# A change to a kernel

A Trainium2 kernel in Tile. Each change is traced through the code before it is run; then its result is given, and at the end why.

## The inputs

From the reference program:

~~~python
D_MODEL = 1024
BATCH = 1
SEQ = 256
DEPTH = 1
HEAD_DIM = 64
ROT_DIM = HEAD_DIM // 4
ROPE_THETA = 500000.0
NORM_EPS = 1e-6
NEG_INF = -1e30
BIG = 1e30
A_HEADS = 8
A_BLOCK = 256
A_TOPK = 3
A_QBLOCK = 64
B_HEADS = 8
B_KV_HEADS = 2
B_GROUP = B_HEADS // B_KV_HEADS
CMP_LEN = 32
CMP_STRIDE = 16
CMP_HIDDEN = 256
SLC_BLOCK = 64
SLC_TOPN = 16
WINDOW = 512
B_QBLOCK = 64
PEER_HEADS = 8
PEER_NKEYS = 128
PEER_N = PEER_NKEYS * PEER_NKEYS
PEER_QDIM = 256
PEER_HALF = PEER_QDIM // 2
PEER_TOPK = 16
PEER_CHUNK = 128
A_WIDTH = A_HEADS * HEAD_DIM
B_WIDTH = B_HEADS * HEAD_DIM
B_KV_WIDTH = B_KV_HEADS * HEAD_DIM
N_BRANCH = 2
IN_COLS = 3 * A_WIDTH + B_WIDTH + 6 * B_KV_WIDTH + 3 * B_HEADS + N_BRANCH * D_MODEL
DEPTH_2 = 2
CHUNK = 64
MEM_LEN = 256
SGU_BLOCK = 128
A_GROUPS = 4
A_WIDTH_2 = D_MODEL // 2
A_GROUP_DIM = A_WIDTH_2 // A_GROUPS
POOL_WINDOWS = (2, 4, 8, 16)
B_WIDTH_2 = D_MODEL // 2
B_GROUP_DIM = B_WIDTH_2 // len(POOL_WINDOWS)
C_WIDTH = D_MODEL
CONV_K = 3
def setup_inputs(seed=0):
    out = dict(first_inputs(seed))
    for name, value in second_inputs(seed + 1).items():
        if name != "x":
            out[name + "_2"] = value
    return out
def setup_inputs(seed=0):
    import zlib
    import numpy as np
    out = dict(_drawn_inputs(seed))
    spreads = {}
    factors = {'b_merge': 3.157,
     'a_q_g': 4.745,
     'a_k_g': 4.021,
     'b_q_g': 4.045,
     'b_kc_g': 6.275,
     'b_ks_g': 5.648,
     'b_kw_g': 5.597,
     'cmp_pos_k': 4.902,
     'cmp_k_b1': 8.0,
     'cmp_k_b2': 8.0,
     'cmp_v_b1': 5.91,
     'cmp_v_b2': 3.634,
     'sgu_ln_g_2': 7.22,
     'sgu_ln_b_2': 25.642,
     'sgu_b_2': 3.167,
     'ffn_conv_b_2': 8.0,
     'pool_scale_2': 3.466}
    for name, (base, spread) in spreads.items():
        noise = np.random.default_rng([zlib.crc32(name.encode()), seed]).standard_normal(out[name].shape)
        drawn = base * np.exp(spread * noise) if base else spread * noise
        out[name] = __import__('jax').numpy.asarray(drawn.astype(out[name].dtype))
    for name, factor in factors.items():
        out[name] = (out[name] * factor).astype(out[name].dtype)
    return out
~~~

## The kernel

This version passes the check below. Parts that the changes do not touch are left out, as marked.

~~~python
from contextlib import ExitStack, contextmanager
import numpy as np
import concourse.bass as bass
import concourse.tile as tile
from concourse import mybir
from concourse._compat import with_exitstack
F32 = mybir.dt.float32
F32R = mybir.dt.float32r
BF16 = mybir.dt.bfloat16
U32 = mybir.dt.uint32
AF = mybir.ActivationFunctionType
ALU = mybir.AluOpType
AX = mybir.AxisListType
PSUM = bass.MemoryType.PSUM
D = 1024
S = 256
NT = 2
KD = D // 128
HD = 64
FF = 2816
MF = FF // 128
ALPHA = (2 * 2) ** 0.25
BIG_NEG = -1e30
PN = 6
FS = 2
LOWEST = -3.0e38
SCALE = HD ** -0.5
# ... lines 28 to 34 stand in the diff
):
    SECTIONS[_name] = _pos
    _pos += _n
N_STREAM = _pos
# ... lines 39 to 45 stand in the diff
    _pos += _n
N_COLS = _pos
# ... lines 48 to 54 stand in the diff
):
    ROWS[_name] = (_pos, _n)
    _pos += _n
N_ROWS = _pos
CST = {}
_pos = 0
for _name, _n in (
    ("ident", 128), ("cmask", 256), ("iota", 128), ("iota16", 16),
    ("rcos", 32), ("rsin", 32), ("kmask", 32), ("kany", 2), ("bdmask", 8), ("sel", 128),
):
    CST[_name] = (_pos, _n)
    _pos += _n
N_CST = _pos
SMALL = {}
_pos = 0
for _name, _n in (
# ... lines 71 to 75 left out
def _shape_constants():
    c = np.zeros((128, N_CST), np.float32)
    def put(name, a):
        o, n = CST[name]
        c[:, o:o + n] = np.asarray(a, np.float32).reshape(128, n)
    p = np.arange(128)
    put("ident", np.eye(128))
    m = np.zeros((128, 256), np.float32)
    m[:, 128:] = np.where(p[None, :] <= p[:, None], 0.0, BIG_NEG)
    put("cmask", m)
    put("iota", np.broadcast_to(p, (128, 128)))
    put("iota16", np.broadcast_to(np.arange(16), (128, 16)))
# ... lines 88 to 90 left out
    put("rcos", np.concatenate([cos, cos], 1).reshape(NT, 128, 16).transpose(1, 0, 2))
    put("rsin", np.concatenate([-sin, sin], 1).reshape(NT, 128, 16).transpose(1, 0, 2))
    n = np.arange(16)
    tok = np.arange(S)
    ok = (n[None, :] < 15) & (16 * n[None, :] + 31 <= tok[:, None])
    put("kmask", np.where(ok, 0.0, BIG_NEG).reshape(NT, 128, 16).transpose(1, 0, 2))
    put("kany", ok.any(1).reshape(NT, 128).T)
    put("bdmask", (p[:, None] // 16 == np.arange(8)[None, :]) & (p[:, None] % 16 < 15))
    sel = np.zeros((128, 2, 64), np.float32)
    for lp in range(2):
        sel[2 * np.arange(64) + lp, lp, np.arange(64)] = 1.0
    put("sel", sel)
    s = np.arange(S)[:, None]
    t = np.arange(S)[None, :]
    band = np.zeros((4, S, S), np.float32)
    for g, w in enumerate((2, 4, 8, 16)):
        cnt = np.minimum(t + 1, w).astype(np.float32)
        band[g] = np.where((s <= t) & (s > t - w), np.float32(1) / cnt, 0).astype(np.float32)
        band[g] -= np.eye(S, dtype=np.float32)
    band = np.ascontiguousarray(band.reshape(4, NT, 128, S).transpose(2, 1, 0, 3))
    return c, band
def _layout(inp):
    g = {k: np.asarray(v) for k, v in inp.items()}
    st = np.empty((N_STREAM, 128, 1024), np.float32)
    def kn(w, n):
        k, cols = w.shape[0] // 128, w.shape[1] // n
        return w.reshape(k, 128, cols, n).transpose(2, 1, 0, 3)
    def put(name, tiles, at=0):
        tiles = tiles.reshape(-1, 128, 1024)
        o = SECTIONS[name] + at
        st[o:o + len(tiles)] = tiles
    def ts(w):
        k = w.shape[0] // 128
# ... lines 124 to 138 stand in the diff
    put("about", ts(g["ab_w_out_2"][0]))
    cin = kn(g["c_w_in_2"][0], 128).reshape(3, 8, 128, 8, 128).transpose(1, 0, 2, 3, 4)
    put("cin", cin)
    put("cout", ts(g["c_w_out_2"][0]))
    for l in range(2):
        put(f"xq{l}", kn(g["xa_wq_2"][l], 128))
        put(f"xk{l}", kn(g["xa_wkv_2"][l][:, :D], 128))
        put(f"xv{l}", ts(g["xa_wkv_2"][l][:, D:]))
        put(f"xo{l}", ts(g["xa_wo_2"][l]))
        fu = kn(g["ffn_w_up_2"][l], 128).reshape(2, MF, 128, KD, 128).transpose(1, 0, 2, 3, 4)
        put(f"fu{l}", fu)
        put(f"fd{l}", g["ffn_w_down_2"][l])
    cols = np.empty((128, N_COLS), np.float32)
    def col(name, a):
        o, n = COLS[name]
# ... lines 154 to 159 stand in the diff
    col("pscale", g["pool_scale_2"])
    col("cconv", g["c_conv_w_2"])
    for l in range(2):
        col(f"fconv{l}", g["ffn_conv_w_2"][l])
        col(f"fcb{l}", g["ffn_conv_b_2"][l])
    rows = np.empty((N_ROWS,), np.float32)
# ... lines 166 to 172 stand in the diff
    row("cvb2", g["cmp_v_b2"])
    row("sgug", g["sgu_ln_g_2"])
    row("sgub", g["sgu_ln_b_2"])
    for l in range(2):
        for a, b in (("mix", "mix"), ("xa", "xa"), ("ff", "ffn")):
            row(f"{a}g{l}", g[f"ln_{b}_g_2"][l])
            row(f"{a}b{l}", g[f"ln_{b}_b_2"][l])
    small = np.empty((128, N_SMALL), np.float32)
    def sm(name, a):
        o, n = SMALL[name]
        small[:, o:o + n] = a.reshape(128, n)
    for a in "kv":
        sm("pos" + a, g[f"cmp_pos_{a}"][0].reshape(16, 128).T)
        sm("cw2" + a, g[f"cmp_{a}_w2"][0].reshape(2, 128, 64).transpose(1, 0, 2))
    u = g["peer_u"][0].reshape(64, 2, 128, 8, 128).transpose(0, 4, 1, 3, 2)
    cst, band = _shape_constants()
    out = {
        "x": g["x"][0], "mem": g["mem_2"][0], "stream": st.reshape(N_STREAM // 2, 2, 128, 1024),
        "u": u, "v": g["peer_v"][0].reshape(64, 2, 128, 1024),
        "cols": cols, "rows": rows.reshape(1, N_ROWS), "small": small, "cst": cst, "band": band,
        "wkg": w[:, 2560:2840].reshape(2, 4, 128, 280).transpose(2, 0, 1, 3),
        "keys": np.concatenate([g["peer_k1"][0].T, g["peer_k2"][0].T], 1),
        "sgu": g["sgu_w_2"][0].transpose(2, 0, 1), "poolw": g["pool_w_2"][0].transpose(1, 0, 2),
    }
    return {k: np.ascontiguousarray(a) for k, a in out.items()}
IN_SHAPES = {
    "x": (S, D), "mem": (S, D), "stream": (N_STREAM // 2, 2, 128, 1024), "u": (64, 128, 2, 8, 128),
    "v": (64, 2, 128, 1024), "cols": (128, N_COLS), "rows": (1, N_ROWS), "small": (128, N_SMALL),
# ... lines 201 to 205 left out
class Side:
    def __init__(self, *gens):
        self.gens = list(gens)
    def add(self, *gens):
        self.gens.extend(gens)
# ... lines 211 to 220 left out
class Builder:
    STEP = 1
    def __init__(self, ctx, tc, ins, dbg=None):
# ... lines 224 to 230 left out
    def pool(self, name, bufs=1, ctx=None, **kw):
        return (ctx or self.ctx).enter_context(self.tc.tile_pool(name=name, bufs=bufs, **kw))
    def t(self, pool, shape, dt=F32, tag=None, bufs=None):
        self.n += 1
        kw = {}
        if tag is not None:
            kw["tag"] = tag
        if bufs is not None:
            kw["bufs"] = bufs
        return pool.tile(list(shape), dt, name=f"{tag or 't'}_{self.n}", **kw)
    def dbg(self, name, ap):
        if name in self.dbg_out:
            self.nc.sync.dma_start(self.dbg_out[name], ap)
    def ps(self, tag="t"):
        return self.t(self.psum, [128, 512], F32, tag=tag, bufs={"acc": 4, "f": 2, "t": 2}[tag])
    def split_into(self, hi, lo, src, scale=None, lo_engine=None):
        nc = self.nc
        if scale is None:
            nc.scalar.activation(hi, src, AF.Copy)
            (lo_engine or nc.vector).tensor_tensor(lo, src, hi, op=ALU.subtract)
        else:
            nc.scalar.activation(hi, src, AF.Copy, scale=scale)
            nc.vector.scalar_tensor_tensor(lo, src, scale, hi, op0=ALU.mult, op1=ALU.subtract)
    def split(self, pool, src, shape, tag, bufs=None, scale=None):
        hi = self.t(pool, shape, F32R, tag=tag + "h", bufs=bufs)
        lo = self.t(pool, shape, F32R, tag=tag + "l", bufs=bufs)
        self.split_into(hi, lo, src, scale)
        return hi, lo
    def mm3(self, out, lhs, rhs, start, stop, **kw):
        mm = self.nc.tensor.matmul
        mm(out, lhs[0], rhs[0], start=start, stop=False, **kw)
        mm(out, lhs[0], rhs[1], start=False, stop=False, **kw)
        mm(out, lhs[1], rhs[0], start=False, stop=stop, **kw)
# ... lines 264 to 270 left out
    def wsplit(self, src, shape=None, own=False):
        pool, tag, bufs = (self.lw, "z", 4) if own else (self.wpool, "w", 3)
# ... lines 273 to 281 left out
        self.split_into(hi, lo, src, lo_engine=eng)
# ... lines 283 to 286 left out
    def w(self, sec, i, shape, own=False):
        i += SECTIONS[sec]
        r = self.raw(("s", i // 2), self.ins["stream"][i // 2].rearrange("j p n -> p j n"))
        return self.wsplit(r[:, i % 2], shape, own)
    def row(self, pool, name, tag, bufs=None, part=None):
        o, k = ROWS[name]
        if part is not None:
            o, k = o + part.start, part.stop - part.start
        r = self.t(pool, [128, k], F32, tag=tag, bufs=bufs)
        self.nc.scalar.dma_start(r, self.ins["rows"][0:1, o:o + k].to_broadcast([128, k]))
        return r
    def col(self, name, i):
        o, _ = COLS[name]
        return self.cols[:, o + i:o + i + 1]
# ... lines 301 to 311 left out
    def transpose_split(self, src, hi, lo, n, t, scale=None, colgain=None, k0=0):
        nc = self.nc
        for c in range(0, n, 4):
            m = min(4, n - c)
            p = self.ps()
            pv = p.rearrange("p (a b) -> p a b", b=128)[:, :m]
            for j in range(m):
                nc.tensor.transpose(pv[:, j], src[:, (c + j) * 128:(c + j + 1) * 128], self.ident)
            dh = hi[:, k0 + c:k0 + c + m, t * 128:(t + 1) * 128]
            dl = lo[:, k0 + c:k0 + c + m, t * 128:(t + 1) * 128]
            if colgain is not None:
                o, _ = COLS[colgain]
                tmp = self.t(self.tmp, [128, 4, 128], F32, tag="tsplit", bufs=2)
                nc.vector.tensor_tensor(
                    tmp[:, :m], pv,
                    self.cols[:, o + c:o + c + m, None].to_broadcast([128, m, 128]), op=ALU.mult)
                pv = tmp[:, :m]
            self.split_into(dh, dl, pv, scale)
    def transpose(self, src, dst, n, t, k0=0, engine=None):
        nc = self.nc
        for c in range(0, n, 4):
            m = min(4, n - c)
            p = self.ps()
            pv = p.rearrange("p (a b) -> p a b", b=128)[:, :m]
            for j in range(m):
                nc.tensor.transpose(pv[:, j], src[:, (c + j) * 128:(c + j + 1) * 128], self.ident)
            self.copy(dst[:, k0 + c:k0 + c + m, t * 128:(t + 1) * 128], pv, engine)
    def copy(self, dst, src, engine=None):
        if engine is self.nc.vector:
            self.nc.vector.tensor_copy(dst, src)
        else:
            self.nc.scalar.activation(dst, src, AF.Copy)
    def new_xT(self):
        hi = self.t(self.xtp, [128, KD, S], F32R, tag="xTh")
        lo = self.t(self.xtp, [128, KD, S], F32R, tag="xTl")
        return hi, lo
    def gemm_tok_gen(self, ps, xT, sec, i0, nk, kx=0, kt=2, order=None):
        order = order or list(range(nk // kt))
        for i in order:
            w = self.w(sec, i0 + i, kt)
            for j in range(kt):
                for t in range(NT):
                    n = w[0].shape[2]
                    self.mm3(ps[t][:, :n],
                             [a[:, kx + i * kt + j, t * 128:(t + 1) * 128] for a in xT],
                             [a[:, j, :] for a in w],
                             i == order[0] and j == 0, i == order[-1] and j == kt - 1)
            yield
    def gemm_tok(self, *a, **kw):
        for _ in self.gemm_tok_gen(*a, **kw):
            pass
    def gemm_ln(self, yT, sec, ln):
        ps = [self.ps("acc") for _ in range(NT)]
# ... lines 365 to 367 left out
        ps = [self.ps("acc") for _ in range(NT)]
# ... lines 369 to 376 left out
    def gemm_feat(self, out, xT, w):
        for k in range(KD):
            self.mm3(out, [a[:, k, :] for a in w], [a[:, k, :] for a in xT], k == 0, k == KD - 1)
# ... lines 380 to 389 left out
    def ln_stats(self, pool, src, n, tag):
        nc = self.nc
        st = self.t(pool, [128, n // 512, 6], F32, tag=tag + "st")
# ... lines 393 to 398 left out
    def ln_apply(self, dst, src, mv, r, g, b, pool, n, tag):
        nc = self.nc
        for c in range(0, n, 512):
            tmp = self.t(pool, [128, 512], F32, tag=tag + "tm")
# ... lines 403 to 406 left out
class ResidualNorm:
    def __init__(self, K, x, name, layer, out=None):
        self.K, self.x, self.out = K, x, out
# ... lines 410 to 412 left out
        self.st = [None] * NT
        self.xT = None
    def part(self, t, c, ps):
        K, nc = self.K, self.K.nc
        if self.r[t] is None:
            self.r[t] = K.t(K.tmp, [128, D], F32, tag="lnr", bufs=2)
            self.st[t] = K.t(K.gb, [128, 2, 6], F32, tag="lnst", bufs=2)
        sl = slice(c * 512, (c + 1) * 512)
        nc.vector.scalar_tensor_tensor(self.r[t][:, sl], self.x[t][:, sl], ALPHA, ps,
                                       op0=ALU.mult, op1=ALU.add)
        nc.vector.bn_stats(self.st[t][:, c], self.r[t][:, sl])
    def finish(self, t):
        K, nc = self.K, self.K.nc
        if self.xT is None and self.out is None:
            self.xT = K.new_xT()
        mv = K.t(K.gb, [128, 2], F32, tag="lnmv", bufs=2)
        nc.vector.bn_aggr(mv, self.st[t].rearrange("p a b -> p (a b)"))
        rs = K.rsqrt(K.gb, mv[:, 1:2], 1, 1.0, 1e-5, "ln")
        y = self.x[t]
        for c in range(2):
            sl = slice(c * 512, (c + 1) * 512)
            K.ln_apply(y[:, sl], self.r[t][:, sl], mv, rs, self.g[:, sl], self.b[:, sl], K.gb, 512, "ln")
            if self.out is not None:
                K.nc.sync.dma_start(self.out[t * 128:(t + 1) * 128, sl], y[:, sl])
            else:
                K.transpose_split(y[:, sl], *self.xT, 4, t, k0=4 * c)
def attention_block(K, x):
    nc, tc = K.nc, K.tc
    with ExitStack() as ctx:
        K.tmp = K.pool("tmp1", 2, ctx)
        P = K.pool("p1", 1, ctx)
        c1 = ExitStack()
        P2 = K.pool("p1b", 2, c1)
        hT = K.new_xT()
        MARK('rms1')
        K.rms_T(K.tmp, x, "norm1", hT)
# ... lines 449 to 455 stand in the diff
        side = Side()
        def norm_rope(t, h0, n, gain):
            q = QK[t][:, h0:h0 + n]
            ms = K.t(P2, [128, n], F32, tag="qms")
            sq = K.t(P2, [128, 8, HD], F32, tag="qsq")[:, :n]
            nc.scalar.activation(sq, q, AF.Square)
            nc.vector.tensor_reduce(ms, sq, axis=AX.X, op=ALU.add)
            r = K.rsqrt(P2, ms, n, 1.0 / HD, 1e-6, f"qn{n}")
            yield
            nc.vector.tensor_tensor(q, q, r[:, :, None].to_broadcast([128, n, HD]), op=ALU.mult)
            if len(gain) == 1:
                nc.gpsimd.tensor_tensor(q, q, hg[:, gain[0]:gain[0] + 1, :].to_broadcast([128, n, HD]),
                                        op=ALU.mult)
            else:
                g4 = hg[:, gain[0]:gain[-1] + 1, None, :].to_broadcast([128, 2, n // 2, HD])
                nc.gpsimd.tensor_tensor(q.rearrange("p (a b) d -> p a b d", a=2),
# ... lines 472 to 476 left out
            nc.gpsimd.tensor_tensor(a, q[:, :, 0:16], cc.to_broadcast([128, n, 16]), op=ALU.mult)
            nc.gpsimd.tensor_tensor(b[:, :, 0:8], q[:, :, 8:16],
                                    ss[:, :, 0:8].to_broadcast([128, n, 8]), op=ALU.mult)
            nc.gpsimd.tensor_tensor(b[:, :, 8:16], q[:, :, 0:8],
                                    ss[:, :, 8:16].to_broadcast([128, n, 8]), op=ALU.mult)
            nc.gpsimd.tensor_tensor(q[:, :, 0:16], a, b, op=ALU.add)
            yield
            K.transpose(q.rearrange("p h d -> p (h d)"), QKT, n // 2, t, k0=h0 // 2)
            yield
        def compress(which, result):
# ... lines 487 to 490 left out
            pv = p[:, 0:256].rearrange("p (g s) -> p g s", g=2)
# ... lines 492 to 498 left out
            R = K.t(P2, [128, 16, 2, 16], F32, tag="cR")
            nc.gpsimd.memset(R, 0.0)
            o, _ = SMALL["pos" + which]
# ... lines 502 to 526 left out
            for m in range(2):
                nc.scalar.activation(hid[:, m], hv[:, m], AF.Gelu_apprx_tanh,
                                     bias=K.col(f"c{which}b1", m))
            o2, _ = SMALL["cw2" + which]
            w2 = K.small[:, o2:o2 + 128].rearrange("p (m d) -> p m d", m=2)
            b2 = K.row(P, f"c{which}b2", "cb2" + which)
            if which == "k":
# ... lines 534 to 540 left out
                nc.vector.tensor_tensor(kc[0:16], p2[0:16, 0:128].rearrange("p (g d) -> p g d", g=2),
                                        b2[0:16, None, :].to_broadcast([16, 2, HD]), op=ALU.add)
                yield
                ks = K.t(P2, [128, 2, HD], F32, tag="kcs")
                nc.vector.tensor_tensor(ks[0:16], kc[0:16], kc[0:16], op=ALU.mult)
                ms = K.t(P2, [128, 2], F32, tag="kcm")
                nc.vector.tensor_reduce(ms[0:16], ks[0:16], axis=AX.X, op=ALU.add)
                v = K.t(P2, [128, 2], F32, tag="kcv")
                nc.vector.tensor_scalar(v[0:16], ms[0:16], 1.0 / HD, 1e-6, op0=ALU.mult, op1=ALU.add)
                r = K.t(P2, [128, 2], F32, tag="kcr")
                nc.gpsimd.tensor_tensor(r[0:16], v[0:16], K.mhalf[0:16].to_broadcast([16, 2]), op=ALU.pow)
                yield
                nc.vector.tensor_tensor(kc[0:16], kc[0:16],
                                        r[0:16, :, None].to_broadcast([16, 2, HD]), op=ALU.mult)
                kg = K.row(P, "kcg", "kcg")
                nc.vector.tensor_tensor(kc[0:16], kc[0:16],
                                        kg[0:16, None, :].to_broadcast([16, 2, HD]), op=ALU.mult)
                yield
                p3 = K.ps()
                nc.tensor.transpose(p3[:, 0:16], kc[0:16].rearrange("p g d -> p (g d)"),
                                    K.ident[0:16, 0:16])
                kt = K.t(P, [128, 16], F32, tag="kcT")
                K.copy(kt, p3[:, 0:16])
                result.append(kt)
                yield
                return
            rep = K.t(P2, [128, 2, 2, 4, 16], F32, tag="crep", bufs=1)
            nc.vector.tensor_copy(
                rep, hid.rearrange("p m (g n) -> p m g n", g=2)[:, :, :, None, :].to_broadcast(
                    [128, 2, 2, 4, 16]))
            yield
            p2 = K.ps()
            for m in range(2):
                nc.tensor.matmul(p2[:, 0:64], rep[:, m].rearrange("p g r n -> p (g r n)"), w2[:, m],
# ... lines 575 to 584 stand in the diff
            for _ in K.gemm_tok_gen(ps, hT, "win", pos, 8, kt=kt):
                side.step(K.STEP)
            return ps
        MARK('qkv')
        kres, vres = [], []
        ps = gemm(0)
        for t in range(NT):
            nc.scalar.activation(BK[t], ps[t][:, 0:256], AF.Copy)
            nc.scalar.activation(QK[t][:, 24:26].rearrange("p h d -> p (h d)"), ps[t][:, 256:384], AF.Copy)
            VS[t] = K.t(P, [128, 128], F32, tag=f"vs{t}")
            K.copy(VS[t], ps[t][:, 384:512], nc.vector)
        side.add(compress("k", kres))
        ps = [K.ps("acc") for _ in range(NT)]
        raw = K.t(K.wpool, [128, 2, 1120], F32, tag="wraw", bufs=3)
        nc.sync.dma_start(raw, K.ins["wkg"])
        for i in range(2):
            w = [K.t(K.wpool, [128, 1120], F32R, tag=g, bufs=3) for g in ("whi", "wlo")]
            K.split_into(w[0], w[1], raw[:, i])
            w = [a.rearrange("p (k n) -> p k n", k=4) for a in w]
            for j in range(4):
                for t in range(NT):
                    K.mm3(ps[t][:, 0:280], [a[:, 4 * i + j, t * 128:(t + 1) * 128] for a in hT],
                          [a[:, j, :] for a in w], i + j == 0, i == 1 and j == 3)
            side.step(2)
        for t in range(NT):
            nc.scalar.activation(QK[t][:, 26:28].rearrange("p h d -> p (h d)"), ps[t][:, 0:128], AF.Copy)
            VW[t] = K.t(P, [128, 128], F32, tag=f"vw{t}")
            K.copy(VW[t], ps[t][:, 128:256], nc.vector)
            th = K.t(P2, [128, 24], F32, tag="th")
            nc.scalar.activation(th, ps[t][:, 256:280], AF.Tanh, scale=0.5)
            nc.vector.tensor_scalar(GB[t].rearrange("p h j -> p (h j)"), th, 0.5, 0.5,
                                    op0=ALU.mult, op1=ALU.add)
        side.add(compress("v", vres))
        side.add(*[norm_rope(t, 24, 4, (3, 4)) for t in range(NT)])
        for c in range(3):
            MARK(f'qkv{c}')
            ps = gemm(4 + 4 * c)
            for t in range(NT):
                src = ps[t].rearrange("p (h d) -> p h d", d=HD)
                dst = QK[t][:, 8 * c:8 * c + 8]
                if c == 2:
                    dst = dst.rearrange("p (i s) d -> p s i d", s=2)
                    src = src.rearrange("p (s i) d -> p s i d", s=2)
                nc.scalar.activation(dst, src, AF.Copy)
            side.add(*[norm_rope(t, 8 * c, 8, (c,)) for t in range(NT)])
        MARK('av')
        ps = gemm(16)
        for t in range(NT):
            VA[t] = K.t(P, [128, 512], F32, tag=f"va{t}")
            K.copy(VA[t], ps[t], nc.vector if t else None)
        side.drain()
        kcT, vbd = kres[0], vres[0]
# ... lines 637 to 676 stand in the diff
                        nc.tensor.matmul(pv[:, j], QKT[s * 64:(s + 1) * 64, q0 + i, t * 128:(t + 1) * 128],
                                         QKT[s * 64:(s + 1) * 64, k_of(i), 0:nkey],
                                         start=False, stop=True, skip_group_check=True)
                    mx = K.t(P2, [128, nh], F32, tag=f"mx{nh}")
                    nc.vector.tensor_reduce(mx, pv, axis=AX.X, op=ALU.max)
                    nb = K.t(P2, [128, nh], F32, tag=f"nb{nh}")
# ... lines 683 to 720 stand in the diff
        def compressed(t):
            st = {}
            def scores():
                mx = K.t(P2, [128, 8], F32, tag="cmx")
                e = K.t(P2, [128, 8, 16], F32, tag="ce")
                mk = K.kmask_bf.rearrange("p (t n) -> p t n", t=NT)[:, t, None, :]
                for s in range(2):
                    ps = K.ps("acc")
                    pv = ps[:, 0:64].rearrange("p (h n) -> p h n", n=16)
                    nc.tensor.matmul(pv, K.ident_bf, mk.to_broadcast([128, 4, 16]), start=True,
                                     stop=False, skip_group_check=True)
                    for i in range(4):
                        nc.tensor.matmul(pv[:, i], QKT[s * 64:(s + 1) * 64, 8 + i, t * 128:(t + 1) * 128],
                                         kcT[s * 64:(s + 1) * 64, :], start=False, stop=True,
                                         skip_group_check=True)
                    mxs = mx[:, 4 * s:4 * s + 4]
                    nc.vector.tensor_reduce(mxs, pv, axis=AX.X, op=ALU.max)
                    nc.vector.tensor_tensor(e[:, 4 * s:4 * s + 4], pv,
                                            mxs[:, :, None].to_broadcast([128, 4, 16]), op=ALU.subtract)
                nc.scalar.activation(e, e, AF.Exp, scale=SCALE)
                sums = K.t(P2, [128, 8], F32, tag="csum")
                nc.vector.tensor_reduce(sums, e, axis=AX.X, op=ALU.add)
                c = K.t(P2, [128, 8], F32, tag="ccf")
# ... lines 744 to 775 stand in the diff
            if i < n:
                stages[i][0]()
            if 1 <= i <= n:
                stages[i - 1][1]()
            if i >= 2:
# ... lines 781 to 812 stand in the diff
            K.gemm_tok(ps, mT, "wout", n * 4, 8)
            for t in range(NT):
                sl = slice(n * 512, (n + 1) * 512)
                nc.vector.tensor_tensor(x1[t][:, sl], x[t][:, sl], ps[t], op=ALU.add)
        K.dbg("x1a", x1[0])
        K.dbg("x1b", x1[1])
    return x1
def mem_transposed(K, pool, pool2, tag):
    nc = K.nc
    mT = (K.t(pool, [128, KD, S], F32R, tag="mTh"), K.t(pool, [128, KD, S], F32R, tag="mTl"))
    for t in range(NT):
        m = K.t(pool2, [128, D], F32, tag=tag)
        nc.sync.dma_start(m, K.ins["mem"][t * 128:(t + 1) * 128, :])
        K.transpose_split(m, mT[0], mT[1], KD, t)
    return mT
def mem_keys(K, pool2, mT, layer, tag, own=False):
    nc = K.nc
    for m in range(0, KD, 2):
        ps = K.ps(tag)
        v = ps.rearrange("p (j n) -> p j n", j=2)
        for j in range(2):
            K.gemm_feat(v[:, j], mT, K.w(f"xk{layer}", m + j, 8, own))
            if j == 0:
                yield
# ... lines 837 to 839 left out
        yield
def mem_values(K, pool2, mT, layer, tag):
    nc = K.nc
    for n in range(2):
        ps = [K.ps(tag) for _ in range(NT)]
        yield from K.gemm_tok_gen(ps, mT, f"xv{layer}", n * 4, 8)
# ... lines 846 to 850 left out
def peer_block(K, x1):
# ... lines 852 to 857 left out
    with ExitStack() as ctx:
        P = K.pool("p2", 1, ctx)
        P2 = K.pool("p2b", 2, ctx)
# ... lines 861 to 863 left out
        with ExitStack() as c2:
# ... lines 865 to 868 left out
            R = K.pool("p2r", 1, c2)
# ... lines 870 to 883 left out
            mT = mem_transposed(K, R, R, "mem")
# ... lines 885 to 922 left out
            for t in range(NT):
# ... lines 924 to 939 left out
                dv = K.t(R2, [128, 8, 16], F32, tag="dv")
# ... lines 941 to 943 left out
                sm = K.t(R2, [128, 8], F32, tag="gsm")
# ... lines 945 to 950 left out
                for j in range(2):
# ... lines 952 to 955 left out
                    for h0 in (0, 4):
                        eq = K.t(R, [128, 64, 16], F32, tag=f"eq{j}")
                        sl = slice(h0 * 16, h0 * 16 + 64)
# ... lines 959 to 967 left out
                pt = K.ps()
                for j in range(3):
                    nc.tensor.transpose(pt[:, j * 128:(j + 1) * 128], srcs[j], K.ident)
                sl = slice(t * 128, (t + 1) * 128)
# ... lines 972 to 983 left out
        def build_gates(half):
# ... lines 985 to 991 left out
            for t0 in range(0, S, 8):
                ps = K.ps()
                pv = ps.rearrange("p (t n) -> p t n", t=8)
# ... lines 995 to 1012 left out
        def expert_in(b):
            ps = K.ps("f")
            pv = ps.rearrange("p (j n) -> p j n", j=2)
# ... lines 1016 to 1023 left out
        acc = [[K.ps("acc") for _ in range(2)] for _ in range(NT)]
# ... lines 1025 to 1039 left out
        for _ in build_gates(0):
# ... lines 1041 to 1049 left out
        for _ in expert_in(AHEAD):
# ... lines 1051 to 1057 left out
        for t in range(NT):
            for n in range(2):
                sl = slice(n * 512, (n + 1) * 512)
# ... lines 1061 to 1064 left out
def mixer_ab(K, x, xT):
    nc = K.nc
    ln = ResidualNorm(K, x, "mix", 0)
    with ExitStack() as ctx:
        P = K.pool("ab", 1, ctx)
        P2 = K.pool("ab2", 2, ctx)
# ... lines 1071 to 1075 left out
        bd = K.t(P, [128, NT, 4, S], F32, tag="band")
# ... lines 1077 to 1079 left out
        yT = (K.t(P, [128, KD, S], F32R, tag="yTh"), K.t(P, [128, KD, S], F32R, tag="yTl"))
        U, V, XB = [], [], []
        for c in (1, 2, 0):
            ps = [K.ps("acc") for _ in range(NT)]
# ... lines 1084 to 1097 left out
            if c == 2:
                for g in range(4):
# ... lines 1100 to 1103 left out
                    pT = K.t(P2, [128, S], F32, tag="plT")
# ... lines 1105 to 1110 left out
        for t in range(NT):
# ... lines 1112 to 1116 left out
            for g in range(4):
                sl = slice(g * 128, (g + 1) * 128)
                nc.vector.scalar_tensor_tensor(ya[:, sl], ps[:, sl], K.col("sgub", g), U[t][:, sl],
                                               op0=ALU.add, op1=ALU.mult)
# ... lines 1121 to 1123 left out
def mixer_c(K, x, xT):
    nc = K.nc
    ln = ResidualNorm(K, x, "mix", 1)
    with ExitStack() as ctx:
        P = K.pool("mc", 1, ctx)
        P2 = K.pool("mc2", 2, ctx)
        yT = (K.t(P, [128, KD, S], F32R, tag="yTh"), K.t(P, [128, KD, S], F32R, tag="yTl"))
# ... lines 1131 to 1150 left out
def cross(K, x, xT, layer):
    nc = K.nc
    ln = ResidualNorm(K, x, "xa", layer)
    with ExitStack() as ctx:
        P = K.pool(f"xa{layer}", 1, ctx)
# ... lines 1156 to 1159 left out
        P2 = K.pool(f"xab{layer}", 2, ctx)
        qT = K.t(P, [128, KD, S], F32, tag="qT")
        yT = (K.t(P, [128, KD, S], F32R, tag="yTh"), K.t(P, [128, KD, S], F32R, tag="yTl"))
        sc = 1.0 / 16.0
        pT = {}
# ... lines 1165 to 1170 left out
        def probs(hp, t):
            if t == 0:
                pT[hp] = K.t(P2, [128, 4, S], F32, tag="pT")
            ps = K.ps("acc")
            pv = ps.rearrange("p (h n) -> p h n", h=2)
# ... lines 1176 to 1184 left out
            sums = K.t(P2, [128, 2], F32, tag="xsm")
            e = K.t(P2, [128, 2, S], F32, tag="xe", bufs=4)
            for hh in range(2):
                nc.scalar.activation(e[:, hh], pv[:, hh], AF.Exp, bias=nb[:, hh:hh + 1], scale=sc,
                                     accum_out=sums[:, hh:hh + 1])
            rs = K.t(P2, [128, 2], F32, tag="xrs")
# ... lines 1191 to 1217 left out
def ffn(K, x, xT, layer, out=None):
# ... lines 1219 to 1221 left out
    with ExitStack() as ctx:
        P2 = K.pool(f"ff{layer}", 2, ctx)
        acc = [[K.ps("acc") for _ in range(2)] for _ in range(NT)]
        def up(m):
# ... lines 1226 to 1264 left out
    K = Builder(ctx, tc, ins, dbg)
    K.cp = K.pool("cp")
    K.psum = K.pool("ps", 4, space=PSUM)
    K.xres = K.pool("xres", 2)
# ... lines 1269 to 1272 left out
    K.kv = [[K.t(dram, [128, 2 * D], F32, tag=f"kv{l}{j}") for j in range(2)] for l in range(2)]
    K.consts = K.t(K.cp, [128, N_CST], F32, tag="cst")
    nc.scalar.dma_start(K.consts, ins["cst"])
    K.cols = K.t(K.cp, [128, N_COLS], F32, tag="cols")
    nc.scalar.dma_start(K.cols, ins["cols"])
    K.small = K.t(K.cp, [128, N_SMALL], F32, tag="small")
    nc.scalar.dma_start(K.small, ins["small"])
    K.ident = K.cst("ident")
    K.mhalf = K.t(K.cp, [128, 1], F32, tag="mhalf")
    nc.vector.memset(K.mhalf, -0.5)
    K.wpool = K.pool("w", 3)
    K.xtp = K.pool("xt", 1)
    K.ident_bf = K.t(K.cp, [128, 128], BF16, tag="identb")
    nc.vector.tensor_copy(K.ident_bf, K.ident)
    K.cmask_bf = K.t(K.cp, [128, 256], BF16, tag="cmaskb")
    nc.vector.tensor_copy(K.cmask_bf, K.cst("cmask"))
    K.kmask_bf = K.t(K.cp, [128, 32], BF16, tag="kmaskb")
# ... lines 1290 to 1292 left out
    K.tmp = K.pool("tmp3", 2)
# ... lines 1294 to 1298 left out
    K.gb = K.pool("gb", 1)
    K.lw = K.pool("lw", 4)
    K.fill = Side(mem_keys(K, K.gb, mem_transposed(K, K.gb, K.tmp, "lnr"), 1, "f", own=True))
# ... lines 1302 to 1305 left out
        K.pool_next = PN
# ... lines 1307 to 1309 left out
        K.pool_next = PN
# ... lines 1311 to 1315 left out
        K.pool_next = PN
# ... lines 1317 to 1328 left out
~~~

## The check

Each version is built for the chip and then run in the instruction-level simulator with its race detector on. The run must end, and the outputs must be finite and agree with the reference within bounds. A version can fail by a data race, a semaphore race, a deadlock, NaN or inf, wrong values, a read of memory that it has not written, or a refusal by the build. The simulator fills memory that was never written with NaN and refuses most reads of bytes that still belong to an earlier tile. Tile gives a tile its slot at its first write; tiles of one tag take their slots in the order in which the code first writes them, while other ready work may be reordered; a deadlock over slots is found when the kernel is built.

## Change 1, to the kernel above

~~~diff
--- before.py
+++ after.py
@@ -28,7 +28,7 @@
 SECTIONS = {}
 _pos = 0
 for _name, _n in (
-    ("win", 36), ("cw1k", 4), ("cw1v", 4), ("up", 8), ("wout", 8), ("wq", 16),
+    ("win", 20), ("wmg", 16), ("cw1k", 4), ("cw1v", 4), ("up", 8), ("wout", 8), ("wq", 16),
     ("abin", 12), ("about", 8), ("cin", 24), ("cout", 8),
     ("xq0", 8), ("xk0", 8), ("xv0", 8), ("xo0", 8), ("fu0", 44), ("fd0", 22),
     ("xq1", 8), ("xk1", 8), ("xv1", 8), ("xo1", 8), ("fu1", 44), ("fd1", 22),
@@ -39,7 +39,7 @@
 COLS = {}
 _pos = 0
 for _name, _n in (
-    ("norm1", 8), ("norm2", 8), ("ckb1", 2), ("cvb1", 2), ("sgub", 4), ("pscale", 4),
+    ("norm1", 8), ("norm2", 8), ("ckb1", 2), ("bmerge", 16), ("cvb1", 2), ("sgub", 4), ("pscale", 4),
     ("cconv", 24), ("fconv0", 66), ("fconv1", 66), ("fcb0", 22), ("fcb1", 22),
 ):
     COLS[_name] = (_pos, _n)
@@ -48,7 +48,7 @@
 ROWS = {}
 _pos = 0
 for _name, _n in (
-    ("bmerge", 2048), ("hgain", 5 * 64), ("kcg", 64), ("ckb2", 64), ("cvb2", 64),
+    ("hgain", 5 * 64), ("kcg", 64), ("ckb2", 64), ("cvb2", 64),
     ("sgug", 512), ("sgub", 512),
     ("mixg0", 1024), ("mixb0", 1024), ("xag0", 1024), ("xab0", 1024), ("ffg0", 1024), ("ffb0", 1024),
     ("mixg1", 1024), ("mixb1", 1024), ("xag1", 1024), ("xab1", 1024), ("ffg1", 1024), ("ffb1", 1024),
@@ -124,15 +124,12 @@
         a = kn(w, 512)
         return a.reshape(a.shape[0], 128, k // 2, 2, 512).transpose(0, 2, 1, 3, 4)
     w = g["w_in"][0]
-    order = [2048, 0, 512, 1536, 1024, 2840, 3352, 3864, 4376]
-    at = 0
-    for c0 in order:
-        put("win", ts(w[:, c0:c0 + 512]), at)
-        at += 4
+    for i, c0 in enumerate((2048, 0, 512, 1536, 1024)):
+        put("win", ts(w[:, c0:c0 + 512]), 4 * i)
+    put("wmg", kn(w[:, 2840:], 128))
     for nm, key in (("cw1k", "cmp_k_w1"), ("cw1v", "cmp_v_w1")):
         put(nm, g[key][0].reshape(4, 4, 128, 256).transpose(0, 2, 1, 3))
-    ua, ub = ts(g["w_up_a"][0]), ts(g["w_up_b"][0])
-    put("up", np.concatenate([ua, ub], 1))
+    put("up", np.concatenate([kn(g["w_up_a"][0], 128), kn(g["w_up_b"][0], 128)], 2))
     put("wout", ts(g["w_out"][0]))
     put("wq", kn(g["peer_wq"][0], 128))
     put("abin", ts(g["ab_w_in_2"][0]))
@@ -154,6 +151,7 @@
         cols[:, o:o + n] = a.reshape(n, 128).T
     col("norm1", g["norm1_g"])
     col("norm2", g["norm2_g"])
+    col("bmerge", g["b_merge"])
     col("ckb1", g["cmp_k_b1"])
     col("cvb1", g["cmp_v_b1"])
     col("sgub", g["sgu_b_2"])
@@ -166,7 +164,6 @@
     def row(name, a):
         o, n = ROWS[name]
         rows[o:o + n] = a.reshape(n)
-    row("bmerge", g["b_merge"])
     row("hgain", np.concatenate([g[k][0] for k in ("a_q_g", "a_k_g", "b_q_g", "b_ks_g", "b_kw_g")]))
     row("kcg", g["b_kc_g"])
     row("ckb2", g["cmp_k_b2"])
@@ -449,7 +446,7 @@
         hg = K.row(P, "hgain", "hg").rearrange("p (h d) -> p h d", d=HD)
         QK = [K.t(P, [128, 28, HD], F32, tag=f"qk{t}") for t in range(NT)]
         BK = [K.t(P, [128, 256], F32, tag=f"bk{t}") for t in range(NT)]
-        TG = [K.t(P, [128, 2048], F32, tag=f"tg{t}") for t in range(NT)]
+        TG = K.t(P, [128, 16, S], F32, tag="tg")
         GB = [K.t(P, [128, 8, 3], F32, tag=f"gb{t}") for t in range(NT)]
         VA, VS, VW = ([None] * NT for _ in range(3))
         QKT = K.t(P, [128, 14, S], F32, tag="qkt")
@@ -575,10 +572,10 @@
                                  start=m == 0, stop=m == 1)
             vr = K.t(P2, [128, HD], F32, tag="vr")
             nc.vector.tensor_tensor(vr, p2[:, 0:64], b2, op=ALU.add)
-            bd = K.t(P2, [128, 8, HD], F32, tag="vbd", bufs=1)
+            bd = K.t(P, [128, 8, HD], F32, tag="vbd")
             nc.vector.tensor_tensor(bd, vr[:, None, :].to_broadcast([128, 8, HD]),
                                     K.cst("bdmask")[:, :, None].to_broadcast([128, 8, HD]), op=ALU.mult)
-            result.append(K.split(P, bd.rearrange("p h d -> p (h d)"), [128, 512], "vbds"))
+            result.append(bd.rearrange("p h d -> p (h d)"))
             yield
         def gemm(pos, n=4, kt=2, tag="acc"):
             ps = [K.ps(tag) for _ in range(NT)]
@@ -637,40 +634,43 @@
         K.dbg("qk0", QK[0])
         c1.close()
         P2 = K.pool("p1c", 2, ctx)
+        o, _ = COLS["bmerge"]
+        hb = K.t(P, [128, 16], F32, tag="hb")
+        nc.vector.tensor_scalar(hb, K.cols[:, o:o + 16], 0.5, None, op0=ALU.mult)
         def merge_gates():
-            for c in range(4):
-                ps = [K.ps("f") for _ in range(NT)]
-                yield from K.gemm_tok_gen(ps, hT, "win", 20 + 4 * c, 8)
-                bm = K.row(P2, "bmerge", "bm", part=slice(c * 512, (c + 1) * 512))
-                for t in range(NT):
-                    z = K.t(P2, [128, 512], F32, tag="z")
-                    nc.vector.tensor_tensor(z, ps[t], bm, op=ALU.add)
-                    nc.scalar.activation(TG[t][:, c * 512:(c + 1) * 512], z, AF.Tanh, scale=0.5)
+            for c in range(0, 16, 2):
+                ps = K.ps("f")
+                v = ps.rearrange("p (j n) -> p j n", j=2)
+                for j in range(2):
+                    K.gemm_feat(v[:, j], hT, K.w("wmg", c + j, 8))
+                    nc.scalar.activation(TG[:, c + j], v[:, j], AF.Tanh, scale=0.5, bias=hb[:, c + j:c + j + 1])
+                    yield
         side.add(merge_gates())
-        Y = [K.t(P, [128, D], F32, tag=f"qk{t}") for t in range(NT)]
-        def apply(out, coef, dst, accumulate):
-            ov = out.rearrange("p (h d) -> p h d", d=HD)
-            cb = coef[:, :, None].to_broadcast([128, 8, HD])
-            dv = dst.rearrange("p (h d) -> p h d", d=HD)
-            if not accumulate:
-                nc.vector.tensor_tensor(dv, ov, cb, op=ALU.mult)
-            else:
-                tmp = K.t(P2, [128, 8, HD], F32, tag="otmp")
-                nc.vector.tensor_tensor(tmp, ov, cb, op=ALU.mult)
-                nc.gpsimd.tensor_tensor(dv, dv, tmp, op=ALU.add)
+        yT = (K.t(P, [128, KD, S], F32R, tag="yTh"), K.t(P, [128, KD, S], F32R, tag="yTl"))
         stages = []
-        def causal(t, name, q0, k_of, v_of, head_of, finish):
+        YT = {}
+        def weigh(pt, e, coef):
+            nc.tensor.matmul(pt, e, coef, start=True, stop=True, skip_group_check=True)
+        def collect(t, br, h, lhs, rhs, first, last):
+            s, i = h % 2, h // 2
+            nc.tensor.matmul(YT[t, br][s * 64:(s + 1) * 64, i * 128:(i + 1) * 128], lhs, rhs,
+                             start=first, stop=last, skip_group_check=True)
+        def done(t, br):
+            p = YT.pop((t, br)).rearrange("p (k n) -> p k n", k=4)
+            sl = slice(t * 128, (t + 1) * 128)
+            K.split_into(yT[0][:, 4 * br:4 * br + 4, sl], yT[1][:, 4 * br:4 * br + 4, sl], p)
+        def causal(t, br, q0, k_of, v_of, head_of, gate, first, last):
             nh = 4 // (t + 1)
             nkey = 128 * (t + 1)
-            st = {}
+            st, begun = {}, set()
             def scores(g0):
                 def f():
-                    if g0 == 0:
-                        st["sums"] = K.t(P2, [128, 8], F32, tag="sm")
+                    sums = K.t(P2, [128, nh], F32, tag=f"sm{nh}")
                     ps = K.ps("acc")
                     pv = ps.rearrange("p (h k) -> p h k", h=nh)
-                    mk = K.cmask_bf[:, 128 * (1 - t):256]
-                    nc.tensor.matmul(pv, K.ident_bf, mk[:, None, :].to_broadcast([128, nh, nkey]),
+                    mk = K.cmask_bf[:, 128:256]
+                    nc.tensor.matmul(pv[:, :, 128 * t:], K.ident_bf,
+                                     mk[:, None, :].to_broadcast([128, nh, 128]),
                                      start=True, stop=False, skip_group_check=True)
                     for j in range(nh):
                         s, i = divmod(g0 + j, 4)
@@ -683,38 +683,41 @@
                     nc.vector.tensor_scalar(nb, mx, -SCALE, None, op0=ALU.mult)
                     e = K.t(P2, [128, nh, nkey], F32, tag="e", bufs=3)
                     for j in range(nh):
-                        h = head_of(g0 + j)
                         nc.scalar.activation(e[:, j], pv[:, j], AF.Exp, bias=nb[:, j:j + 1], scale=SCALE,
-                                             accum_out=st["sums"][:, h:h + 1])
-                    st["e", g0] = e
+                                             accum_out=sums[:, j:j + 1])
+                    c = K.t(P2, [128, nh], F32, tag=f"cf{nh}")
+                    nc.vector.reciprocal(c, sums)
+                    if gate is not None:
+                        nc.vector.tensor_tensor(c, c, GB[t][:, g0:g0 + nh, gate], op=ALU.mult)
+                    dg = K.t(P2, [128, nh, 128], F32, tag="dg", bufs=3)
+                    nc.vector.tensor_tensor(dg, K.ident[:, None, :].to_broadcast([128, nh, 128]),
+                                            c[:, :, None].to_broadcast([128, nh, 128]), op=ALU.mult)
+                    st["e", g0] = e, dg
                 return f
             def turn(g0):
                 def f():
-                    e = st.pop(("e", g0))
+                    e, dg = st.pop(("e", g0))
                     pt = K.ps()
                     ptv = pt.rearrange("p (a b) -> p a b", b=128)
                     for j in range(nh):
                         for kt in range(t + 1):
-                            nc.tensor.transpose(ptv[:, j * (t + 1) + kt],
-                                                e[:, j, kt * 128:(kt + 1) * 128], K.ident)
+                            weigh(ptv[:, j * (t + 1) + kt], e[:, j, kt * 128:(kt + 1) * 128], dg[:, j])
                     st["p", g0] = K.t(P2, [128, 4, 128], F32, tag="pT")
                     K.copy(st["p", g0], ptv, nc.vector)
                 return f
             def values(g0):
                 def f():
-                    if g0 == 0:
-                        st["out"] = K.ps("acc")
+                    if first and g0 == 0:
+                        YT[t, br] = K.ps("acc")
                     pT = st.pop(("p", g0))
                     for j in range(nh):
                         h = head_of(g0 + j)
                         for kt in range(t + 1):
-                            nc.tensor.matmul(st["out"][:, h * 64:(h + 1) * 64], pT[:, j * (t + 1) + kt],
-                                             v_of(kt, h), start=kt == 0, stop=kt == t,
-                                             skip_group_check=True)
-                    if g0 + nh == 8:
-                        r = K.t(P2, [128, 8], F32, tag="rs")
-                        nc.vector.reciprocal(r, st["sums"])
-                        finish(st["out"], r)
+                            collect(t, br, h, v_of(kt, h), pT[:, j * (t + 1) + kt],
+                                    first and h % 2 not in begun, last and kt == t)
+                            begun.add(h % 2)
+                    if last and g0 + nh == 8:
+                        done(t, br)
                 return f
             for g0 in range(0, 8, nh):
                 stages.append((scores(g0), turn(g0), values(g0)))
@@ -744,32 +747,27 @@
                 nc.vector.reciprocal(c, sums)
                 nc.vector.tensor_tensor(c, c, GB[t][:, :, 0], op=ALU.mult)
                 nc.vector.tensor_scalar(c, c, K.cst("kany")[:, t:t + 1], None, op0=ALU.mult)
-                st["e"], st["c"] = e, c
+                nc.vector.tensor_tensor(e, e, c[:, :, None].to_broadcast([128, 8, 16]), op=ALU.mult)
+                st["e"] = e
             def turn():
                 pt = K.ps()
                 nc.tensor.transpose(pt[:, 0:128], st["e"].rearrange("p h n -> p (h n)"), K.ident)
-                st["p"] = K.split(P2, pt[:, 0:128], [128, 128], "cpT")
+                st["p"] = K.t(P2, [128, 128], F32, tag="cpT")
+                K.copy(st["p"], pt[:, 0:128], nc.vector)
             def values():
-                out = K.ps("acc")
-                K.mm3(out, st["p"], vbd, True, True)
-                apply(out, st["c"], Y[t][:, 512:1024], True)
+                for i in range(4):
+                    nc.tensor.matmul(YT[t, 1][:, i * 128:(i + 1) * 128], vbd[:, i * 128:(i + 1) * 128],
+                                     st["p"], start=False, stop=False, skip_group_check=True)
             stages.append((scores, turn, values))
-        def finish_a(t):
-            return lambda out, r: apply(out, r, Y[t][:, 0:512], False)
-        def finish_b(t, b):
-            def f(out, r):
-                c = K.t(P2, [128, 8], F32, tag="bcf")
-                nc.vector.tensor_tensor(c, r, GB[t][:, :, 1 + b], op=ALU.mult)
-                apply(out, c, Y[t][:, 512:1024], b > 0)
-            return f
         for t in range(NT):
-            causal(t, "a", 0, lambda i: 4 + i, lambda kt, h: VA[kt][:, h * 64:(h + 1) * 64],
-                   lambda j: (j % 4) * 2 + j // 4, finish_a(t))
+            causal(t, 0, 0, lambda i: 4 + i, lambda kt, h: VA[kt][:, h * 64:(h + 1) * 64],
+                   lambda j: (j % 4) * 2 + j // 4, None, True, True)
             for b, (kk, V) in enumerate(((12, VS), (13, VW))):
-                causal(t, "b", 8, lambda i, kk=kk: kk,
+                causal(t, 1, 8, lambda i, kk=kk: kk,
                        lambda kt, h, V=V: V[kt][:, (h // 4) * 64:(h // 4) * 64 + 64],
-                       lambda j: j, finish_b(t, b))
-            compressed(t)
+                       lambda j: j, 1 + b, b == 0, b == 1)
+                if b == 0:
+                    compressed(t)
         MARK('attn')
         n = len(stages)
         for i in range(n + 2):
@@ -781,32 +779,20 @@
                 stages[i - 2][2]()
             side.step(1)
         side.drain()
-        K.dbg("y0", Y[0])
-        K.dbg("y1", Y[1])
         MARK('up')
-        yT = K.new_xT()
-        for t in range(NT):
-            K.transpose_split(Y[t], yT[0], yT[1], 8, t)
-        M = [K.t(P, [128, D], F32, tag=f"qk{t}") for t in range(NT)]
-        mT = None
-        for n in range(2):
-            pa = [K.ps("acc") for _ in range(NT)]
-            K.gemm_tok(pa, yT, "up", n * 4, 4)
-            pb = [K.ps("f") for _ in range(NT)]
-            K.gemm_tok(pb, yT, "up", n * 4 + 2, 4, kx=4)
-            for t in range(NT):
-                m1 = K.t(P2, [128, 512], F32, tag="z")
-                m2 = K.t(P2, [128, 512], F32, tag="otmp")
-                sl = slice(n * 512, (n + 1) * 512)
-                nc.vector.scalar_tensor_tensor(m1, TG[t][:, sl], 1.0, pa[t], op0=ALU.add, op1=ALU.mult)
-                nc.vector.scalar_tensor_tensor(m2, TG[t][:, D + n * 512:D + (n + 1) * 512], 1.0, pb[t],
-                                               op0=ALU.add, op1=ALU.mult)
-                nc.gpsimd.tensor_tensor(M[t][:, sl], m1, m2, op=ALU.add)
+        mT = K.new_xT()
+        for m in range(KD):
+            ps = K.ps("f")
+            v = ps.rearrange("p (j n) -> p j n", j=2)
+            w = K.w("up", m, 8)
+            for k in range(KD):
+                K.mm3(v[:, k // 4], [a[:, k] for a in w], [a[:, k] for a in yT], k % 4 == 0, k % 4 == 3)
+            mm = [K.t(P2, [128, S], F32, tag=f"mm{j}") for j in range(2)]
+            for j in range(2):
+                nc.vector.scalar_tensor_tensor(mm[j], TG[:, 8 * j + m], 1.0, v[:, j], op0=ALU.add, op1=ALU.mult)
+            nc.gpsimd.tensor_tensor(mm[0], mm[0], mm[1], op=ALU.add)
+            K.split_into(mT[0][:, m], mT[1][:, m], mm[0], 0.5)
         MARK('wout')
-        mT = K.new_xT()
-        for c in range(2):
-            for t in range(NT):
-                K.transpose_split(M[t][:, c * 512:], mT[0], mT[1], 4, t, scale=0.5, k0=4 * c)
         x1 = x
         for n in range(2):
             ps = [K.ps("acc") for _ in range(NT)]
~~~

### Trace

1. The diff, hunk by hunk.
- `SECTIONS`: `win` goes from 36 to 20 and `wmg` 16 follows. `COLS` gains `bmerge` 16, and `ROWS` loses it.
- `_layout`: the gate columns and `up` are repacked as feature-major tiles.
- `TG` becomes one tile `[128,16,S]`.
- `vbd` moves into `P`, unsplit.
- `hb`, a feature-major `merge_gates`, `yT` in `P` and the dict `YT` are new; `Y` and `apply` go.
- `causal`: narrower mask, per-stage `sums`, new `cf`, `dg`, `weigh` and `collect`.
- `compressed`: normalised `e`, plain `cpT`, accumulation into `YT[t,1]`.
- The `up` phase is feature-major, with `mm0`, `mm1` and `mT`.

2. Weight layout. `w_in` has 1536+512+768+24+2048 = 4888 columns, so `w[:, 2840:]` is 2048 wide. `kn(…,128)` gives (16,128,8,128): 16 stream tiles. 20+16 equals the old 36, so later sections keep their places. `wmg` starts at 20 and `up` at 44, both even, so pairs (c, c+1) share one `raw`. For `up`, each half is (8,128,4,128); joined on axis 2 this is (8,128,8,128), 8 tiles. Slices k 0–3 hold branch a and 4–7 branch b, which is how the loop uses them.

3. Gates. `col` stores `a.reshape(16,128).T`, so column c+j holds the bias of feature chunk c+j on partitions. `gemm_feat` gives features on partitions and 256 tokens. Old: tanh(0.5(z+b)). New: `scale=0.5, bias=hb` with hb = 0.5b, the same value. `hb` is written by `nc.vector.tensor_scalar(hb, …)` before `side.add`. For j=1 the start clears the bank's bits, but the j=0 group has ended and the data stays. ScalarE reading `v[:, 0]` while TensorE fills `v[:, 1]` shares a bank, and Tile orders same-bank accesses by two engines within a tensor.

4. Mask. Is a start over part of the bank enough? For t=1, nh=2: the mask covers columns 128–255 of each head with M=128. The Trainium skill's PSUM page states that the clear covers the whole 2 KiB bank on the written quadrants. The QK matmuls with `start=False` then overwrite columns 0–127 and add on 128–255. Dropping the zero mask block changes nothing. For t=0 the slice is the full 4×128. Matmuls keep program order, so the mask is first.

5. Scaling. `weigh` computes eᵀ·diag(c): element [k,q] = e[q,k]·c[q], a scaled transpose. `dg` is `[128,nh,128]`, all F32. Every block is start/stop in itself, so bits cleared by the next block do no harm. `c` is indexed by j; for branch b `head_of` is the identity, so `GB[t][:, g0:g0+nh, gate]` matches. Branch a has no gate. The `accum_out` columns 0..nh-1 are all written before `reciprocal(c, sums)`.

6. `collect`. out = Vᵀ·pT, `[64,128]`, at partitions 64·(h%2), columns 128·(h//2): feature h·64+d, as `yT` chunk 4·br+h//2 needs. Starts, b=0, t=0: h=0 starts (quadrants 0,1), h=1 starts (quadrants 2,3), h=2 onward do not. t=1: h=0 kt=0 starts; `begun.add` follows, so kt=1 adds. Branch a: heads 0,2,4,6 then 1,3,5,7; the start at h=1 touches only the upper quadrants. Could the h=1 start wipe h=0's bits, making later branches overwrite? The clear reaches only the quadrants written, so h=0's bits survive.
All of these matmuls use K=128 from partition 0, so no different row tiles write the bank. Output at partition 64 with M=64 is a legal column tile: the skill's TensorE page lists 0/32/64/96 as starts. How the builder derives the position is not printed.

7. Order for `YT[t,1]`. Stages are b=0, compressed, b=1, and `values` run in list order. For t=0 the b=0 values come two stages before, then `compressed` with `start=False` over 128 partitions, adding to bits already set by all 8 heads, then b=1 with `first` False. `done` runs at g0+nh==8 of b=1. The dict key exists at each use and is popped afterwards. `vbd[:, i*128:(i+1)*128]` is `[128 (h,n),128]`, `st["p"]` is `[128 (h,n),128 q]`: right shapes, F32 both. `e*c` includes `kany`, so token rows with no key give 0.

8. Do the `acc` slots deadlock? There are 4 banks. `YT[1,1]` is held for 4+1+4 stages; around a hand-over `YT[1,0]` may still be draining in `done`. At least two banks then serve scores, and `compressed` takes two in turn. A score bank is released by its max and exp, which wait on nothing held back. A strict rotation would block here: the fourth later score would wait for `YT`. However slots come from a free pool, so a long-lived bank simply stays out of it. `t` is used by `turn` alone, and `f` by gates and then `up`.

9. Lifetimes. `vbd` was in the pool closed by `c1.close()`; it is in `P` now, so the later read is of live bytes. `yT` is written by four `done` calls: chunks 0–3 and 4–7 for each t, covering 8×256 before `up`. `mT = K.new_xT()` takes over `hT`'s slot; `side.drain()` precedes it, so `hT`'s readers are all traced and the release waits for them. `dg` and `e` have 3 buffers and are read one iteration later; `pT` has 2.

10. `up`. k=4 starts in the same bank after group 0 ended; its data stays. (TG+1)·v takes one PSUM input. The GpSimd add is SBUF only. `split_into(…, 0.5)` supplies the factor that the old transposes supplied. `wout` finds features on partitions, tokens along free, as before.

11. Space per partition. `P` gains 16384 (`yT`) + 64 and loses 2048 net (`vbds` against `vbd`): about +14 KiB. `p1c` loses `bm`, `z`, `otmp` (12 KiB) and 1 KiB of `cpT`, and gains `dg` 6 KiB and `mm` 4 KiB. Printed tags of `p1` sum to about 73 KiB, `w` about 54, `xt` 16, `cp` about 6, `p1c` a little over 20. `tmp1` and `xres` are partly unprinted. The visible total of about 170 KiB leaves a good 35 KiB for them; the full sum cannot be formed.

12. Forecast. No fault shows in indices, flags, lifetimes or orders. The riskiest new access is the long accumulation in `YT[t,1]`, closed by `first and h % 2 not in begun` together with the per-quadrant clear. The remaining doubts are the unseen space sum and the long-held `acc` bank. The expectation is that the version passes.

Verdict before the run: it passes the check (chance of passing: 83 in 100).

### Result

The version passed the check.

## Why change 1 passed

A near version read memory that it had not written, or went out of bounds:

~~~text
RuntimeError: Attempt to read data for psum tensor acc_261_1157 (id: 40) accessed memory that's potentially conflicting with
  - acc_145_715 (line 237, id: 23)
~~~

From that version to this one:

~~~diff
--- before.py
+++ after.py
@@ -663,5 +663,5 @@
             nh = 4 // (t + 1)
             nkey = 128 * (t + 1)
-            st = {}
+            st, begun = {}, set()
             def scores(g0):
                 def f():
@@ -711,10 +711,10 @@
                         YT[t, br] = K.ps("acc")
                     pT = st.pop(("p", g0))
-                    heads = [head_of(g0 + j) for j in range(nh)]
-                    for j, h in enumerate(heads):
+                    for j in range(nh):
+                        h = head_of(g0 + j)
                         for kt in range(t + 1):
-                            head = first and kt == 0 and g0 == 0 and h % 2 not in [x % 2 for x in heads[:j]]
-                            collect(t, br, h, v_of(kt, h), pT[:, j * (t + 1) + kt], head,
-                                    last and kt == t)
+                            collect(t, br, h, v_of(kt, h), pT[:, j * (t + 1) + kt],
+                                    first and h % 2 not in begun, last and kt == t)
+                            begun.add(h % 2)
                     if last and g0 + nh == 8:
                         done(t, br)
~~~

The easiest place to break is the start flag of the `YT` banks, above all for branch a. There `head_of` is `lambda j: (j % 4) * 2 + j // 4`, so j = 0 to 3 gives heads 0, 2, 4, 6, and odd heads first appear at g0 = 4. `collect` puts odd heads on partitions 64–127.

The near version's flag required `g0 == 0`. With nh = 4 (t = 0) the first stage holds only even heads, and with nh = 2 (t = 1) only 0 and 2. No odd head of branch a ever started, and the upper two quadrants kept the written-bits of the bank's earlier tile. The message names such a pair: `acc_261_1157` against `acc_145_715`. That `acc_261_1157` is a branch-a `YT` tile is likely; the message does not say so.

This version keeps `begun` across all stages of one `causal` call and tests `first and h % 2 not in begun`, so h = 1 starts at g0 = 4. That late start leaves the even heads' bits alone: by the Trainium skill's PSUM page the clear covers the whole bank only on the quadrants written, and without a start a matmul adds where a bit is set. Branch b meets heads 0 and 1 in its first stage under either flag.

On a chip. No chip run of this version is shown, and a pass in the simulator leaves that open.

The trace in hindsight. The forecast was right. Step 6 decided it: it ran branch a as "heads 0,2,4,6 then 1,3,5,7" and closed the late start by the per-quadrant clear. Step 12 then names `YT[t,1]` as the riskiest bank; the near version's flag was sound there, and the place it broke was `YT[t,0]`. Step 8 is false for one case: "A score bank is released by its max and exp" does not hold in `compressed`, where the max and the `ALU.subtract` read the bank and Exp works on `e` in SBUF. The pass settles step 8's doubt over slots and step 11's unformed space sum, which rested on left-out tiles, and step 6's open point on how the builder takes the output at partition 64.

To carry over. When a PSUM tile is accumulated over several stages and partition halves, list in issue order the first matmul into each half and check that exactly that one carries the start, following the real head order rather than the stage number.
